# A change to a kernel

A Trainium2 kernel in raw Bass. Each change is traced through the code before it is run; then its result is given, and at the end why.

## The inputs

From the reference program:

~~~python
D_MODEL = 1024
BATCH = 1
SEQ = 2048
DEPTH = 1
HEAD_DIM = 64
RWKV_HEADS = 8
RWKV_WIDTH = RWKV_HEADS * HEAD_DIM
DECAY_LORA = 32
AAA_LORA = 32
ATTN_HEADS = 8
ATTN_WIDTH = ATTN_HEADS * HEAD_DIM
MIX_WIDTH = RWKV_WIDTH + ATTN_WIDTH
Q_RANK = 256
KV_RANK = 128
IDX_HEADS = 4
IDX_DIM = 64
TOPK_MAX = 256
Q_BLOCK = 128
NORM_EPS = 1e-6
LN_EPS = 1e-5
GN_EPS = 64e-5
SHIFT_SIZES = [RWKV_WIDTH, RWKV_WIDTH, RWKV_WIDTH, DECAY_LORA, AAA_LORA]
SHIFT_COLS = sum(SHIFT_SIZES)
IN_SIZES = [SHIFT_COLS, RWKV_WIDTH, Q_RANK, KV_RANK, IDX_DIM, IDX_HEADS, ATTN_WIDTH]
IN_COLS = sum(IN_SIZES)
SHIFT_SPLITS = np.cumsum(SHIFT_SIZES)[:-1].tolist()
IN_SPLITS = np.cumsum(IN_SIZES)[:-1].tolist()
N_MIXERS = 2
N_MEM = 256
MIX_WIDTH_2 = D_MODEL
MEM_HEADS = 4
MEM_WIDTH = MIX_WIDTH_2 // 4
MEM_HEAD_DIM = MEM_WIDTH // MEM_HEADS
MAIN_WIDTH = MIX_WIDTH_2 - MEM_WIDTH
MLA_HEADS = 12
QK_NOPE = 64
QK_ROPE = 32
V_HEAD = MAIN_WIDTH // MLA_HEADS
Q_LORA = (3 * D_MODEL) // 8
def setup_inputs(seed=0):
    out = dict(first_inputs(seed))
    for name, value in second_inputs(seed + 1).items():
        if name != "x":
            out[name + "_2"] = value
    return out
def setup_inputs(seed=0):
    import zlib
    import numpy as np
    out = dict(_drawn_inputs(seed))
    spreads = {}
    factors = {'k_k': 8.0,
     'gn_g': 2.846,
     'gn_b': 7.29,
     'q_norm_g': 6.982,
     'kv_norm_g': 8.0,
     'kidx_g': 7.654,
     'kidx_b': 8.0,
     'norm_g_l0_2': 8.0,
     'q_norm_g_l0_2': 8.0,
     'kv_norm_g_l0_2': 8.0,
     'mem_norm_g_l0_2': 8.0,
     'final_norm_g_2': 2.791}
    for name, (base, spread) in spreads.items():
        noise = np.random.default_rng([zlib.crc32(name.encode()), seed]).standard_normal(out[name].shape)
        drawn = base * np.exp(spread * noise) if base else spread * noise
        out[name] = __import__('jax').numpy.asarray(drawn.astype(out[name].dtype))
    for name, factor in factors.items():
        out[name] = (out[name] * factor).astype(out[name].dtype)
    return out
~~~

## The kernel

This version passes the check below. Parts that the changes do not touch are left out, as marked.

~~~python
import math
from contextlib import ExitStack
import numpy as np
import concourse.bass as bass
from concourse import mybir
F32 = mybir.dt.float32
FR = mybir.dt.float32r
BF16 = mybir.dt.bfloat16
I32 = mybir.dt.int32
ALU = mybir.AluOpType
ACT = mybir.ActivationFunctionType
AX = mybir.AxisListType.X
T = 2048
D = 1024
NT = T // 128
# ... lines 16 to 19 left out
N_EARLY = 4
# ... lines 21 to 33 left out
class Book:
# ... lines 35 to 39 left out
    def close(self):
        self.open = None
# ... lines 42 to 46 left out
        self.name, self.sem, self.by, self.at, self.book = name, sem, by, {}, book
    def up(self, *key):
        if not self.sem.known:
            assert key not in self.at, (self.name, key)
            self.sem.count += self.by
            self.at[key] = self.sem.count
            self.book.note("up", (id(self), key))
        return self.sem.handle, self.by
# ... lines 55 to 58 left out
    def then_inc(self, sem, by):
        return self
def each(ap):
    return math.prod(ap.shape[1:])
class Desk:
# ... lines 64 to 70 left out
    def wait_ge(self, signal, *key):
        if any(isinstance(k, int) and k < 0 for k in key):
            return
        if self.e is None:
            self.book.note("wait", (id(signal), key))
            return
        value = signal.at[key]
        if self.past.get(signal.sem, 0) < value:
            self.past[signal.sem] = value
            self.e.wait_ge(signal.sem.handle, value)
# ... lines 81 to 91 left out
    def dma(self, out, src):
        return self.e.dma_start(out, src) if self.e else self.idle(0.1, "dma")
    def mm(self, out, a, b, start=True, stop=True):
# ... lines 95 to 100 left out
    def act(self, out, src, f, bias=0.0, scale=1.0, acc=None):
        if not self.e:
            table = {ACT.Sqrt: "root", ACT.Exp: "exp", ACT.Tanh: "exp"}.get(f)
            return self.idle(0.1 + 0.00098 * each(out) + (0.19 if acc is not None else 0.0), table)
        if acc is None:
            return self.e.activation(out, src, f, bias=bias, scale=scale)
        return self.e.activation(out, src, f, bias=bias, scale=scale, accum_out=acc)
    def tt(self, out, a, b, op):
        return self.e.tensor_tensor(out, a, b, op) if self.e else self.vector(out)
    def ts(self, out, a, s1, s2, op0, op1=None):
        if not self.e:
            return self.vector(out)
        if op1 is None:
            return self.e.tensor_scalar(out, a, s1, None, op0)
        return self.e.tensor_scalar(out, a, s1, s2, op0, op1)
    def stt(self, out, a, s, b, op0, op1):
        if not self.e:
            return self.vector(out)
        return self.e.scalar_tensor_tensor(out=out, in0=a, scalar=s, in1=b, op0=op0, op1=op1)
# ... lines 120 to 123 left out
    def recip(self, out, a):
        return self.e.reciprocal(out, a) if self.e else self.vector(out, 0.15, 0.0063)
    def reduce(self, out, a, op, negate=False):
        return self.e.tensor_reduce(out, a, AX, op, negate=negate) if self.e else self.vector(a)
# ... lines 128 to 140 left out
class Order:
# ... lines 142 to 144 left out
    def bank(self, k, n=0):
# ... lines 146 to 154 left out
    def settle(self):
        place = {k: n for n, k in enumerate(self.pieces)}
        made = {x[1] for parts in self.books.values() for _, items in parts for x in items if x[0] == "up"}
        lanes = {}
# ... lines 159 to 165 left out
        free, table, at = {e: 0.0 for e in lanes}, {e: "exp" for e in lanes}, {}
# ... lines 167 to 171 left out
        while any(lanes[e] for e in lanes):
# ... lines 173 to 196 left out
            last = t
            for y in items:
                if y[0] == "claim":
                    some = sorted((empty(n), n) for n in range(len(used)) if empty(n) is not None)[:len(y[1])]
# ... lines 201 to 205 left out
            for y in items:
                if y[0] == "op":
# ... lines 208 to 211 left out
                    last = t + (7.0 if y[2] == "dma" else 0.2)
# ... lines 213 to 218 left out
def spread(ap, n):
    return ap.unsqueeze(2).broadcast_to([ap.shape[0], ap.shape[1], n])
# ... lines 221 to 225 left out
def program(nc, A):
    ctx = ExitStack()
    with ctx:
# ... lines 229 to 246 left out
        big = ctx.enter_context(nc.psum_tensor("psum", [128, 4096], F32))
        bank = [big[:, 512 * i:512 * i + 512] for i in range(8)]
        scratch = {}
        for name, shape in (("q", [768, T]), ("sg", [512, T]), ("gaT", [512, T]), ("bon", [512, T]), ("ckvT", [128, T]), ("kidx", [128, T]),
# ... lines 251 to 253 left out
            scratch[name] = nc.dram_tensor("scr_" + name, shape, F32, kind="Internal").ap()
        for name, rows in (("hT", D), ("c2", 640), ("qn", 768), ("qr", 384), ("kn", 768)):
            for part in ("h", "l"):
                scratch[name + part] = nc.dram_tensor(f"scr_{name}{part}", [rows, T], F32, kind="Internal").ap()
        for name, rows in (("krr", 64), ("qm", 256), ("cos", 128), ("sin", 128)):
            scratch[name] = nc.dram_tensor("scr_" + name, [rows, T], F32, kind="Internal").ap()
        scratch["keys"] = nc.dram_tensor("scr_keys", [16, 128, 2, 512], F32, kind="Internal").ap()
        scratch["bias"] = nc.dram_tensor("scr_bias", [N_EARLY, 128, 1024], BF16, kind="Internal").ap()
        scratch["mrow"] = nc.dram_tensor("scr_mrow", [48, 4, 128], F32, kind="Internal").ap()
        def feat(name):
            return scratch[name].rearrange("(k p) t -> p k t", p=128)
# ... lines 265 to 276 left out
        class Stack:
            def __init__(self):
                self.c = ExitStack()
            def sb(self, name, shape, dt=F32):
                return self.c.enter_context(nc.sbuf_tensor(name, shape, dt))
            def two(self, name, shape, dt=F32, n=2):
                return [self.sb(f"{name}{i}", shape, dt) for i in range(n)]
# ... lines 284 to 297 left out
        SA = Stack()
# ... lines 299 to 304 left out
        under = Stack()
# ... lines 306 to 308 left out
        raw = SA.two("raw", [128, 4, 512])
# ... lines 310 to 356 left out
        def weave(weight, *lists):
            marked = []
            for n, x in enumerate(lists):
                at, all_ = 0.0, sum(weight(k) for k in x)
# ... lines 361 to 557 left out
        early.bank = lambda k, e: bank[4 + e]
# ... lines 559 to 666 left out
        def before(k, n=1):
# ... lines 668 to 767 left out
        def pe_a(q):
            q.wait_ge(d_cst)
            for k in q.pieces(turns_a):
# ... lines 771 to 786 left out
                elif what in ("half", "p"):
# ... lines 788 to 791 left out
                    h, wh, wl = xc[c % 2], wah[s % 4], wal[s % 4]
# ... lines 793 to 854 left out
        def act_a(q):
# ... lines 856 to 859 left out
            for k in q.pieces(turns_a):
# ... lines 861 to 925 left out
                elif what == "sum":
# ... lines 927 to 931 left out
                    q.act(rs[:, :], bank[small[k][0]], ACT.Sqrt, bias=eps[:, n // 2:n // 2 + 1],
                          scale=(1.0 / 256, 1.0 / 128, 1.0 / 64)[n]).then_inc(*a_act.up("sqrt", c, n))
# ... lines 934 to 1214 left out
        sb, two = P2.sb, P2.two
# ... lines 1216 to 1253 left out
        bias = two("bias", [128, T], BF16, n=3)
# ... lines 1255 to 1260 left out
        mx = two("mx", [128, 8], n=4)
# ... lines 1262 to 1376 left out
        late.bank = turns_2.bank
# ... lines 1378 to 1471 left out
        def pe_2(q):
            for k in q.pieces(turns_2):
# ... lines 1474 to 1580 left out
                elif what in ("gn0", "gn1", "gn2"):
                    i = k[1]
                    last = {"gn0": "yc", "gn1": "gv", "gn2": "yn"}[what]
# ... lines 1584 to 1662 left out
        def act_2(q):
            for k in q.pieces(turns_2):
# ... lines 1665 to 1697 left out
                elif what == "exp":
                    b, x = k[1:]
                    N = 128 * (nth(b) + 1)
                    for e in range(2):
                        p = Pb[pbuf(x, e)][:, 0:N]
                        q.wait_ge(t_dve, "max", b, x, e)
                        q.act(p, p, ACT.Exp, bias=mx[pbuf(x, e)][:, 4:5],
                              acc=sums(b)[:, 2 * x + e:2 * x + e + 1]).then_inc(*t_act.up("exp", b, x, e))
# ... lines 1706 to 1917 left out
        class Mix:
            def __init__(self, name, source, weight, resid, gain, top):
# ... lines 1920 to 1922 left out
                if top:
# ... lines 1924 to 1931 left out
                    later = two(f"{name}_r", [128, D])
# ... lines 1933 to 1946 left out
                    self.cs = two(f"{name}_cs", [128, 512])
# ... lines 1948 to 1958 stand in the diff
                    self.spare = two(f"{name}_s", [128, 2, 512], FR) + [sb(f"{name}_s2", [128, 2, 512])]
                    self.yh = two(f"{name}_yh", [128, 8, 128], FR)
                    self.yl = two(f"{name}_yl", [128, 8, 128], FR)
                    self.junk = sb(f"{name}_j", [128, D], BF16)
                    self.pad = [sb(f"{name}_pad1", [128, 4608])]
                    self.wh = sb(f"{name}_wh", [128, 8, D], FR)
                    self.wl = sb(f"{name}_wl", [128, 8, D], FR)
                self.ss = sb(f"{name}_ss", [128, 3 * NT])
                if top:
                    self.raw = [x[:, :] for x in self.o + self.g + self.x[1:3]]
                else:
                    self.raw = [x[:, :] for x in self.o[2:3] + self.g + early + self.o[0:1]]
                S.c.close()
                self.top = top
# ... lines 1973 to 1979 stand in the diff
                    order += [("half", last, 0), ("half", last, 1)]
# ... lines 1981 to 1987 stand in the diff
                        order += [("y", n), ("split", n), ("x", n)]
# ... lines 1989 to 2000 stand in the diff
                        if top:
                            order += [("second", n - 1), ("turn", n - 1, 0), ("turn", n - 1, 1), ("keep", n - 1)]
                    if top and n == 13:
# ... lines 2004 to 2012 stand in the diff
                return slice(128 * n, 128 * n + 128)
            def kept(self, i):
                if i < 4:
                    sl = slice(128 * i, 128 * i + 128)
                    return hc[0][:, 0, :, sl], hc[0][:, 1, :, sl]
                return self.hh[i % 2][:, :, :], self.hl[i % 2][:, :, :]
        def weight_upper(q, M, c):
            q.wait_ge(M.d_w[c], c)
# ... lines 2021 to 2027 stand in the diff
                q.wait_ge(e_dve, "y", 2 * i + 1)
            q.wait_ge(M.pe, "mm", i - 2, 1)
            q.act(M.yh[i % 2][:, :, :], M.y[i % 3][:, :, :], ACT.Copy).then_inc(*M.act.up("yh", i))
        def y_lower(q, M, i):
            q.wait_ge(M.act, "yh", i)
# ... lines 2033 to 2038 stand in the diff
                    c = k[1]
                    if c == 6 and M.top:
# ... lines 2041 to 2055 stand in the diff
                    if i == 10 and M.top:
                        q.dma(raw_w[0][:, :, :], A["w_in2"][0]).then_inc(*d_w4[0].up(0))
                elif k[0] == "x":
                    i = k[1]
                    if M.top and i == 0:
                        continue
                    if M.top and i in (1, 2):
                        q.wait_ge(M.dve, "wl", 5 + i)
# ... lines 2064 to 2079 left out
                elif k[0] == "keep" and k[1] > 3:
# ... lines 2081 to 2084 left out
                    q.dma(feat("hTh")[:, :, sl], M.hh[i % 2].bitcast(F32)[:, :, :]).then_inc(*M.d_hh[i % 2].up(i))
                    q.wait_ge(M.dve, "hl", i, 1)
                    q.wait_ge(M.d_hl[i % 2], max(i - 2, 3) if i > 5 else -1)
                    q.dma(feat("hTl")[:, :, sl], M.hl[i % 2].bitcast(F32)[:, :, :]).then_inc(*M.d_hl[i % 2].up(i))
# ... lines 2089 to 2102 left out
            if M.top:
# ... lines 2104 to 2106 left out
                    q.wait_ge(M.d_cs[e], 3)
            for i in range(NT - 3, NT):
# ... lines 2109 to 2127 stand in the diff
                    i, n = k[1], k[2]
                    b = bank[2 * (i % 2) + n]
                    h, l = M.yh[i % 2], M.yl[i % 2]
                    sl = slice(512 * n, 512 * n + 512)
                    q.wait_ge(M.dve, "yl", i)
# ... lines 2133 to 2140 stand in the diff
                    t.then_inc(*M.pe.up("mm", i, n))
                elif k[0] == "turn":
# ... lines 2143 to 2153 left out
        def mix_act(q, M):
            q.dma(M.gf[:, :], M.gain).then_inc(*M.d_g.up())
            if M.top:
                q.dma(M.g2[:, :], A["g_row2"]).then_inc(*M.d_g2.up())
            if M.top:
                q.dma(M.raw[7], M.weight[7]).then_inc(*M.d_w[7].up(7))
            for k in q.pieces(M.order):
                if k[0] == "w":
# ... lines 2162 to 2167 stand in the diff
                    i = k[1]
                    q.wait_ge(M.dve, "o", i, 1)
                    q.wait_ge(M.act, "sq", i - 1)
                    q.act(M.junk[:, :], M.o[i % 3][:, :], ACT.Square, acc=M.ss[:, i:i + 1]).then_inc(*M.act.up("sq", i))
                elif k[0] == "second":
# ... lines 2173 to 2175 left out
                    q.act(M.hjunk[:, :], M.g[i % 3][:, :], ACT.Square, acc=M.hss[:, i:i + 1]).then_inc(*M.act.up("hsq", i))
                elif k[0] == "turn":
# ... lines 2178 to 2181 left out
                    q.act(M.kept(i)[0][:, 4 * j:4 * j + 4, :], quads(bank[4 + (2 * i + j) % 4]), ACT.Copy).then_inc(*M.act.up("hh", i, j))
                elif k[0] == "first4":
                    q.wait_ge(M.dve, "arg", 3, 1)
                    q.wait_ge(d_w4[0], 0)
                    q.act(w4h[0][:, :, :], raw_w[0][:, :, :], ACT.Copy).then_inc(*b_act.up("wh", 0))
# ... lines 2187 to 2191 left out
        def mix_dve(q, M):
            for k in q.pieces(M.order):
# ... lines 2194 to 2205 stand in the diff
                    i, n = k[1], k[2]
                    sl = slice(512 * n, 512 * n + 512)
# ... lines 2208 to 2246 left out
                elif k[0] == "angle" and k[3] == 1:
# ... lines 2248 to 2266 left out
                    q.stt(M.rest[:, :], M.turns[:, :], -c1, M.ang[:, :], ALU.mult, ALU.add).then_inc(*M.dve.up("rest1", c, f))
                    q.wait_ge(M.dve, "rest1", c, f)
                    q.stt(M.rest[:, :], M.turns[:, :], -c2, M.rest[:, :], ALU.mult, ALU.add).then_inc(*M.dve.up("rest2", c, f))
# ... lines 2270 to 2273 left out
                    q.ts(M.rest[:, :], M.rest[:, :], 3.1415925, -3.1415925, ALU.min, ALU.max).then_inc(*M.dve.up("arg", c, f))
        def mix_pool(q, M):
# ... lines 2276 to 2283 stand in the diff
                    q.ts(M.ss[:, NT + i:NT + i + 1], M.ss[:, i:i + 1], 1.0 / D, 1e-6, ALU.mult, ALU.add).then_inc(*M.pool.up("ms", i))
                    q.wait_ge(M.pool, "ms", i)
                    q.tt(M.ss[:, 2 * NT + i:2 * NT + i + 1], M.ss[:, NT + i:NT + i + 1], neghalf[:, 0:1],
                         ALU.pow).then_inc(*M.pool.up("rs", i))
                elif k[0] == "second":
# ... lines 2289 to 2305 left out
        def load_h(q, c):
            sl = chunk(c)
            q.dma(hc[c % 3].bitcast(F32)[:, 0, :, :], feat("hTh")[:, :, sl]).then_inc(*d_h[c % 3].up(c, 0))
            q.dma(hc[c % 3].bitcast(F32)[:, 1, :, :], feat("hTl")[:, :, sl]).then_inc(*d_h[c % 3].up(c, 1))
# ... lines 2310 to 2329 left out
        for half_ in range(2):
# ... lines 2331 to 2343 left out
            at = order_4.index(("p", s0, 2 * half_ + 1))
# ... lines 2345 to 2409 left out
        def pe_4(q):
            for k in order_4:
                if k[0] == "p":
# ... lines 2413 to 2415 left out
                    h, wh, wl = hc[c % 3], w4h[s % 5], w4l[s % 5]
# ... lines 2417 to 2442 left out
        def act_4(q):
            for k in order_4:
# ... lines 2445 to 2486 left out
                elif k[0] == "sum":
# ... lines 2488 to 2492 left out
                    q.act(z4[:, :], bank[5 + n % 2], ACT.Sqrt, bias=half[:, 20:21],
                          scale=1.0 / (256 if g else 384)).then_inc(*b_act.up("sqrt", g, c))
# ... lines 2495 to 2551 left out
        SH = Stack()
# ... lines 2553 to 2560 left out
        krr = SH.two("krr", [64, 512])
        rot1 = SH.two("rot1", [128, 512])
        rot2 = SH.two("rot2", [128, 512])
        eh = SH.two("eh", [128, 512], FR, n=5)
        wqh = SH.sb("wqh", [128, 12, 3, 128], FR)
        wql = SH.sb("wql", [128, 12, 3, 128], FR)
# ... lines 2567 to 2572 stand in the diff
        d_sel = landing("sel")
        SH.c.close()
        P6.c.close()
        H0.c.close()
# ... lines 2577 to 2598 left out
        after = order_h.index(("qr", 3, 1))
# ... lines 2600 to 2650 left out
        def sp_heads(q):
            for k in q.pieces(turns_h):
# ... lines 2653 to 2667 left out
                elif k[0] in ("qn", "qr2", "kn"):
# ... lines 2669 to 2671 left out
                    rows = slice(128 * t, 128 * t + 128)
# ... lines 2673 to 2809 left out
        def dve_heads(q):
            for k in q.pieces(turns_h):
# ... lines 2812 to 2872 left out
                elif what == "mk":
                    j = k[1]
                    q.wait_ge(m_act, "km", j)
                    q.tt(kml[:, j, :], bank[5 + j][:, 0:256], kmh.bitcast(F32)[:, j, :], ALU.subtract).then_inc(*m_dve.up("km", j))
        def pool_heads(q):
            for k in q.pieces(turns_h):
# ... lines 2879 to 2882 left out
                q.ts(mss[:, 2 + i:3 + i], mss[:, i:i + 1], 1.0 / D, 1e-6, ALU.mult, ALU.add).then_inc(*m_pool.up("ms", i))
                q.wait_ge(m_pool, "ms", i)
                q.tt(mss[:, 4 + i:5 + i], mss[:, 2 + i:3 + i], neghalf[:, 0:1], ALU.pow).then_inc(*m_pool.up("rs", i))
        S5 = Stack()
# ... lines 2887 to 2892 left out
        for x, some in (("KNh", KNh), ("KNl", KNl), ("QNl", QNl), ("QRl", QRl), ("QNh", QNh), ("QNl", QNl), ("QRh", QRh), ("QRl", QRl)):
            some.append(S5.sb(f"{x}{len(some)}", [128, 1024], FR))
        PT = S5.two("PT", [128, 4, 512], n=4)
        part5 = S5.two("part", [128, 2, 512])
        all5 = [S5.two(f"all{i}", [128, 2, 512]) for i in range(2)]
        rc5 = S5.sb("rc5", [128, 4, 128])
        Pm = S5.two("Pm", [128, 512])
        PTm = S5.two("PTm", [128, 4, 128])
        mx5 = S5.two("mx5", [128, 8], n=4)
# ... lines 2902 to 2907 stand in the diff
        msc = 0.125
        d_knh, d_knl, d_qnh, d_qnl, d_qrh, d_qrl = (landings("knh", 2), landings("knl", 2), landings("qnh", 3), landings("qnl", 3),
                                                    landings("qrh", 3), landings("qrl", 3))
        d_gat, d_y5, d_qm, d_gam = landings("gat", 2), landings("y5", 2), landings("qm", 2), landings("gam", 2)
        d_neg, d_mrow = landings("neg", 2), landings("mrow", 4)
        q_pe, q_act, q_dve, q_pool = signal("q_pe"), signal("q_act"), signal("q_dve"), signal("q_pool")
        e_pe, e_act, e_dve = signal("e_pe"), signal("e_act"), signal("e_dve")
        NUN = 24
        NST = 8 * NUN
# ... lines 2917 to 2920 left out
        order_5 = [("gat", 0), ("load", 1)]
        passes = passes[16:]
        for g in range(NST + 8):
# ... lines 2924 to 2934 left out
            order_5 += with_row(now[:many - 1])
            if 1 < g < NST + 2:
# ... lines 2937 to 2945 stand in the diff
                if r == 1:
                    order_5.append(("fold", u - 1))
                order_5.append(("acc", g - 2))
            if u and r == 2:
                order_5 += [("half", u - 1, 0), ("half", u - 1, 1)]
        seq_max = [k[1:] for k in firsts] + [k[1:] for k in order_5 if k[0] == "max"]
# ... lines 2952 to 2985 left out
        def zero_row(q, i, a):
            ps = slice(64 * a + 32, 64 * a + 64)
            rows, ones = QRl[i][ps, :].rearrange("p (n t) -> p n t", n=8), rep(one[ps, :], 8)
# ... lines 2989 to 2993 left out
        mix2 = Mix("m2", "y2T", A["w_out2"], scratch["x1"], A["final_g2"], False)
        qmh.append(mix2.spare[0])
        qml.append(mix2.spare[1])
        gam.append(mix2.spare[2])
        done = order_5.index(("acc", NST - 1)) + 1
        end_5 = order_5[done:]
        assert [k[0] for k in end_5] == ["half"] * 2 + ["sum"] + ["rc"] * 4 + ["out"]
# ... lines 3001 to 3012 stand in the diff
            for w in range(2):
                q.dma(scratch["y2T"][64 * h:64 * h + 64, columns(u, w)].rearrange("p (a t) -> p a t", a=4),
                      y5[u % 2][64 * w:64 * w + 64, :, :]).then_inc(*d_y5[u % 2].up(u, w))
        def load_memory(q, m):
            sl = slice(512 * m, 512 * m + 512)
# ... lines 3018 to 3024 stand in the diff
        def sum_pe(q, u):
# ... lines 3026 to 3029 left out
            t.then_inc(*q_pe.up("sum", u))
        def end_dve(q, k):
            u = k[1]
            if k[0] == "rc":
                x = k[2]
                q.wait_ge(q_pe, "sum", u)
                if x == 0:
                    q.wait_ge(q_dve, "y", u - 1)
                q.recip(rc5[:, x, :], bank[6 + u % 2][:, 128 * x:128 * x + 128]).then_inc(*q_dve.up("rc", u, x))
            else:
                q.wait_ge(q_dve, "rc", u, 3)
                q.tt(y5[u % 2][:, :, :], y5[u % 2][:, :, :], rc5[:, :, :], ALU.mult).then_inc(*q_dve.up("y", u))
        def weight_after_heads(q, c):
            p = NST // 2 - 1 if c > 3 else NST // 2 - 2
            q.wait_ge(q_pe, "pv", p, 1)
            q.wait_ge(q_pool, "add", 2 * p + 1)
            weight_lower(q, mix2, c)
        def half_pool(q, u, w):
            a = all5[u % 2][w]
# ... lines 3049 to 3055 stand in the diff
            m, ts_ = i // 4, slice(128 * (i % 4), 128 * (i % 4) + 128)
# ... lines 3057 to 3063 stand in the diff
                        ps = slice(64 * e, 64 * e + 64)
                        t = q.mm(bank[4 + e][:, 0:256], Q[m % 2][ps, j, ts_], K[ps, j, :], x == 0, x == 2)
                t.then_inc(*e_pe.up("s", n))
            elif k[0] == "m2":
                q.wait_ge(e_dve, "p", n)
                if n == 0:
                    q.wait_ge(q_dve, "rc", NUN - 2, 3)
                q.wait_ge(e_act, "x", n - 1)
                for a in range(4):
                    t = q.turn(bank[6][:, 128 * a:128 * a + 128], Pm[n % 2][:, 128 * a:128 * a + 128], ident)
                t.then_inc(*e_pe.up("t", n))
            else:
                q.wait_ge(e_act, "x", n)
                q.wait_ge(e_dve, "y", n - 1)
# ... lines 3078 to 3083 stand in the diff
                        t = q.mm(value_bank(n)[64 * e:64 * e + 64, 0:128], vm[:, a, 128 * j + 64 * e:128 * j + 64 * e + 64],
                                 PTm[n % 2][:, 2 * e + a, :], a == 0, a == 1)
                t.then_inc(*e_pe.up("v", n))
        def memory_act(q, k):
            if k[0] == "mq":
# ... lines 3089 to 3104 stand in the diff
                q.wait_ge(e_pe, "v", n - 2)
                q.act(PTm[n % 2][:, :, :], quads(bank[6]), ACT.Copy).then_inc(*e_act.up("x", n))
        def memory_dve(q, k):
# ... lines 3108 to 3132 stand in the diff
                q.wait_ge(d_gam[m % 2], m)
                if n == 0:
                    q.wait_ge(q_pe, "pv", NST // 2 - 1, 1)
                q.wait_ge(mix2.dve, "yl", i - 3)
                q.stt(mix2.y[i % 3][:, 6 + j, :], value_bank(n)[:, 0:128], 0.5, gam[m % 2][:, j, ts_], ALU.mult,
                      ALU.mult).then_inc(*e_dve.up("y", n))
        def sp_5(q):
            for k in order_5:
# ... lines 3141 to 3156 left out
                    store_heads(q, k[1])
                elif k[0] == "early":
# ... lines 3159 to 3164 stand in the diff
        def max_at(n):
            return (4, 6)[n % 2] if n < 16 else 4
# ... lines 3167 to 3188 left out
        def pe_5(q):
            for k in order_5:
# ... lines 3191 to 3222 left out
                elif what == "pv":
# ... lines 3224 to 3228 left out
                    q.wait_ge(q_act, "exp", 2 * p + 1, 1)
# ... lines 3230 to 3232 left out
                            t = q.mm(bank[6 + u % 2][64 * w:64 * w + 64, :], V[c // 8][:, c % 8, 64 * h:64 * h + 64], PT[(2 * p + w) % 4][:, a, :],
                                     j == 0 and a == 0, j == 3 and a == 3)
# ... lines 3235 to 3241 stand in the diff
                if k[0] == "s":
                    g = k[1]
                    q.wait_ge(q_pe, "pv", g // 2 - 2, 1)
# ... lines 3245 to 3247 left out
                    for e in range(2):
                        q.wait_ge(q_pe, "s", g, e)
                        q.act(PT[g % 4][:, 2 * e:2 * e + 2, :], big[:, 1024 * e:1024 * e + 1024].rearrange("p (a b) -> p a b", a=2), ACT.Exp,
# ... lines 3251 to 3256 stand in the diff
            q.wait_ge(q_pe, "max", v, b, x)
            q.wait_ge(q_dve, "neg", v - 2)
            at = 512 * max_at(num_max[(v, b, x)])
            q.reduce(m8[v % 2][:, 2 * b + x:2 * b + x + 1], big[:, at:at + 1024], ALU.max, True).then_inc(*q_dve.up("max", v, b, x))
            if (b, x) == (3, 1):
# ... lines 3262 to 3264 left out
                q.tt(negm[v % 2][:, :], m[:, :, 0], m[:, :, 1], ALU.min).then_inc(*q_dve.up("neg", v))
        def dve_5(q):
            for k in order_5:
# ... lines 3268 to 3270 left out
                elif what == "acc":
                    g = k[1]
                    u, w = g // 8, g % 2
                    if g % 8 > 1:
                        q.wait_ge(q_pool, "add", g)
                        if g % 8 > 3:
                            q.wait_ge(q_dve, "acc", g - 2)
                        q.tt(all5[u % 2][w][:, :, :], all5[u % 2][w][:, :, :], part5[w][:, :, :], ALU.add).then_inc(*q_dve.up("acc", g))
                elif what == "fold":
                    u = k[1]
                    q.wait_ge(q_pe, "pv", 4 * u + 3, 1)
                    q.wait_ge(d_gat[u % 2], u, 1)
                    q.wait_ge(d_y5[u % 2], u - 2, 1)
# ... lines 3284 to 3291 stand in the diff
            for i in (1, 2):
                for a in range(2):
                    zero_row(q, i, a).then_inc(*q_pool.up("zero", i, a))
                    q.wait_ge(q_pool, "zero", i, a)
            for k in order_5:
                if k[0] == "s":
# ... lines 3298 to 3300 left out
                    q.wait_ge(q_act, "exp", g, 1)
                    if g == 2:
                        q.wait_ge(ended["sp"], 4)
                    if g % 8 < 2:
                        q.wait_ge(q_pe, "sum", u - 2)
                        q.tt(all5[u % 2][w][:, :, :], p[:, 0:2, :], p[:, 2:4, :], ALU.add).then_inc(*q_pool.up("add", g))
                    else:
                        if g % 8 > 3:
                            q.wait_ge(q_dve, "acc", g - 2)
                        elif u:
                            q.wait_ge(q_dve, "acc", 8 * u - 2 + w)
# ... lines 3312 to 3380 left out
def arrange(inp):
# ... lines 3382 to 3420 left out
    low = np.tile(np.stack([g["w_up"][0], g["a_up"][0]], axis=1), (3, 1, 1))
# ... lines 3422 to 3439 left out
def kernel(**inputs):
# ... lines 3441 to 3444 left out
    A = {k: nc.dram_tensor("in_" + k, a.shape, mybir.dt.from_np(a.dtype), kind="ExternalInput").ap()
         for k, a in arrays.items()}
    A["out"] = nc.dram_tensor("out_0", (T, D), F32, kind="ExternalOutput").ap()
# ... lines 3448 to 3450 left out
~~~

## The check

Each version is built for the chip and then run in the instruction-level simulator with its race detector on. The run must end, and the outputs must be finite and agree with the reference within bounds. A version can fail by a data race, a semaphore race, a deadlock, NaN or inf, wrong values, a read of memory that it has not written, or a refusal by the build. The simulator fills memory that was never written with NaN and refuses most reads of bytes that still belong to an earlier tile.

## Change 1, to the kernel above

~~~diff
--- before.py
+++ after.py
@@ -1948,11 +1948,16 @@
                     self.d_g2, self.d_pos, self.d_cs = landing(name + "g2"), landing(name + "pos"), landings(name + "cs", 2)
                     self.d_hh, self.d_hl = landings(name + "hh", 2), landings(name + "hl", 2)
                 else:
-                    self.y = two(f"{name}_y", [128, 8, 128], n=3)
+                    self.gf = sb(f"{name}_g", [128, D])
+                    later = two(f"{name}_y", [128, 8, 128])
                     self.x = two(f"{name}_r", [128, D], n=3)
+                    under = Stack()
+                    under.sb(f"{name}_past", [128, D])
+                    self.first_h = under.sb(f"{name}_fh", [128, 8, 128], FR)
+                    under.c.close()
                     self.o = two(f"{name}_o", [128, D], n=3)
                     self.g = two(f"{name}_q", [128, D], n=3)
-                    self.gf = sb(f"{name}_g", [128, D])
+                    self.y = [sb(f"{name}_y2", [128, 8, 128])] + later
                     under = Stack()
                     early = under.two(f"{name}_e", [128, D], n=3)
                     under.c.close()
@@ -1973,7 +1978,6 @@
                 self.d_g, self.d_w = landing(name + "g"), landings(name + "w", 8)
                 self.d_y, self.d_r, self.d_o = landings(name + "y", 3), landings(name + "r", 3), landings(name + "o", 3)
                 self.pe, self.act, self.dve, self.pool = [signal(f"{name}_{e}") for e in ("pe", "act", "dve", "pool")]
-                self.low = [self.pool if not top and c > 4 else self.dve for c in range(8)]
                 order = []
                 if not top:
                     last = 23
@@ -1981,7 +1985,7 @@
                 def memory(t):
                     some = [("m3", t - 2)] if 1 < t < 2 * NT + 2 else []
                     some += [("m2", t - 1)] if 0 < t < 2 * NT + 1 else []
-                    some += [("m1", t)] if t < 2 * NT else []
+                    some += [("m1", t), ("p", t)] if t < 2 * NT else []
                     return some + ([("mq", (t + 5) // 8)] if t % 8 == 3 and t + 5 < 2 * NT else [])
                 for n in range(NT + 4):
                     if n < NT:
@@ -1989,12 +1993,13 @@
                     if top and n < 4:
                         order += [("w", 2 * n), ("w", 2 * n + 1)]
                     if n == 0 and not top:
-                        order += [("m3", 0)] + memory(3) + [("w", c) for c in range(3, 8)]
+                        order += [("m1", 2), ("p", 2), ("w", 4), ("mm0", 0), ("m2", 2), ("m1", 3), ("p", 3), ("w", 5), ("mm0", 1), ("mq", 1)]
+                        order += memory(4) + [("w", 6), ("w", 7), ("mm0", 2)] + memory(5) + [("mm0", 3)]
                     if n < NT:
                         for x in range(2):
-                            order += ([] if top else memory(2 * n + x + 4)) + [("mm", n, x)]
-                            if not top and (n, x) == (0, 0):
-                                order += [("sum", last)] + [("rc", last, z) for z in range(4)] + [("out", last)]
+                            order += ([] if top or n == 0 else memory(2 * n + x + 4)) + [("mm", n, x)]
+                        if n == 0 and not top:
+                            order += [("sum", last)] + [("rc", last, z) for z in range(4)] + [("out", last)]
                         order.append(("norm", n))
                     if 0 < n <= NT:
                         order += [("store", n - 1)]
@@ -2004,9 +2009,9 @@
                         order += [("first4",)]
                     if top and 4 <= n < 12:
                         order += [("angle", (n - 4) // 2, (n - 4) % 2, x) for x in range(3)]
-                lanes = {"y": "y", "x": "x", "split": "split", "w": "w", "mm": "mm", "norm": "norm", "store": "store", "second": "second",
+                lanes = {"y": "y", "x": "x", "split": "split", "w": "w", "mm": "mm", "mm0": "mm", "norm": "norm", "store": "store", "second": "second",
                          "turn": "turn", "keep": "store", "first4": "first4", "half": "end", "sum": "end", "rc": "end", "out": "end",
-                         "mq": "mq", "m1": "m1", "m2": "m2", "m3": "m3"}
+                         "mq": "mq", "m1": "m1", "m2": "m2", "m3": "m3", "p": "p"}
                 self.order = Order(order, lambda k: lanes.get(k[0], "angle"), as_listed=() if top else ("pe",))
             def rows_of(self, i):
                 n = (i + 4) % NT if self.top else i
@@ -2021,7 +2026,7 @@
             q.act(M.wh[:, c, :], M.raw[c], ACT.Copy).then_inc(*M.act.up("wh", c))
         def weight_lower(q, M, c):
             q.wait_ge(M.act, "wh", c)
-            q.tt(M.wl[:, c, :], M.raw[c], M.wh[:, c, :].bitcast(F32), ALU.subtract).then_inc(*M.low[c].up("wl", c))
+            q.tt(M.wl[:, c, :], M.raw[c], M.wh[:, c, :].bitcast(F32), ALU.subtract).then_inc(*M.dve.up("wl", c))
         def y_upper(q, M, i):
             q.wait_ge(M.d_y[i % 3], i)
             if not M.top:
@@ -2033,6 +2038,20 @@
             q.wait_ge(M.pe, "mm", i - 2, 1)
             q.tt(M.yl[i % 2][:, :, :], M.y[i % 3][:, :, :], M.yh[i % 2].bitcast(F32)[:, :, :],
                  ALU.subtract).then_inc(*M.dve.up("yl", i))
+        def first_parts(M):
+            return (M.yh[0], M.yl[0]) if M.top else (M.first_h, first_l)
+        def rows_upper(q, j):
+            at = slice(6, 8) if j else slice(0, 6)
+            if j:
+                q.wait_ge(e_dve, "y", 1)
+            else:
+                q.wait_ge(mix2.d_y[0], 0)
+            q.act(mix2.first_h[:, at, :], mix2.y[0][:, at, :], ACT.Copy).then_inc(*mix2.act.up("rows", j))
+        def rows_lower(q, j):
+            at = slice(6, 8) if j else slice(0, 6)
+            q.wait_ge(mix2.act, "rows", j)
+            t = q.tt(first_l[:, at, :], mix2.y[0][:, at, :], mix2.first_h.bitcast(F32)[:, at, :], ALU.subtract)
+            t.then_inc(*(mix2.dve.up("yl", 0) if j else mix2.dve.up("rows")))
         def mix_sp(q, M):
             for k in q.pieces(M.order):
                 if k[0] == "w":
@@ -2041,15 +2060,12 @@
                         q.dma(M.raw[c], M.weight[c]).then_inc(*M.d_w[c].up(c))
                 elif k[0] == "y":
                     i = k[1]
-                    if M.top and i < 3:
+                    if M.top and i < 3 or i == 0:
                         continue
                     q.wait_ge(M.dve, "yl", i - 3)
                     if M.top:
                         q.dma(M.y[i % 3][:, :, :], feat(M.source)[:, :, M.rows_of(i)]).then_inc(*M.d_y[i % 3].up(i))
                     else:
-                        if i == 0:
-                            q.wait_ge(d_y5[0], NUN - 2, 1)
-                            q.wait_ge(d_y5[1], NUN - 3, 1)
                         if i == NT // 2:
                             q.wait_ge(d_y5[1], NUN - 1, 1)
                         q.dma(M.y[i % 3][:, 0:6, :], feat(M.source)[:, 0:6, M.rows_of(i)]).then_inc(*M.d_y[i % 3].up(i))
@@ -2109,19 +2125,21 @@
                 q.wait_ge(M.d_o[i % 3], i)
         def mix_pe(q, M):
             for k in q.pieces(M.order):
-                if k[0] == "mm" and k[1] == 0:
-                    x = k[2]
-                    h, l = M.yh[0], M.yl[0]
-                    q.wait_ge(M.dve, "yl", 0)
-                    for c in range(4 * x, 4 * x + 4):
-                        q.wait_ge(M.low[c], "wl", c)
+                if k[0] == "mm0" or M.top and k == ("mm", 0, 0):
+                    h, l = first_parts(M)
+                    if M.top or k[1] == 3:
+                        q.wait_ge(M.dve, "yl", 0)
+                    else:
+                        q.wait_ge(mix2.dve, "rows")
+                    for c in range(8) if M.top else range(2 * k[1], 2 * k[1] + 2):
+                        q.wait_ge(M.dve, "wl", c)
                         last = []
                         for n in range(2):
                             sl = slice(512 * n, 512 * n + 512)
                             q.mm(bank[n], h[:, c, :], M.wh[:, c, sl], c == 0, False)
                             q.mm(bank[n], h[:, c, :], M.wl[:, c, sl], False, False)
                             last.append(q.mm(bank[n], l[:, c, :], M.wh[:, c, sl], False, c == 7))
-                    if x:
+                    if M.top or k[1] == 3:
                         for n in range(2):
                             last[n].then_inc(*M.pe.up("mm", 0, n))
                 elif k[0] == "mm" and k[1]:
@@ -2133,8 +2151,10 @@
                     q.wait_ge(M.dve, "o", i - 2, n)
                     if not M.top and i == 1:
                         q.wait_ge(e_dve, "y", 3 - 2 * n)
+                    if not M.top and (i, n) == (2, 1):
+                        q.wait_ge(e_dve, "y", 5)
                     for c in range(8):
-                        q.wait_ge(M.low[c], "wl", c)
+                        q.wait_ge(M.dve, "wl", c)
                         q.mm(b, h[:, c, :], M.wh[:, c, sl], c == 0, False)
                         q.mm(b, h[:, c, :], M.wl[:, c, sl], False, False)
                         t = q.mm(b, l[:, c, :], M.wh[:, c, sl], False, c == 7)
@@ -2162,6 +2182,8 @@
                     weight_upper(q, M, k[1])
                 elif k[0] in ("mq", "m1", "m2"):
                     memory_act(q, k)
+                elif k == ("split", 0) and not M.top:
+                    rows_upper(q, 1)
                 elif k[0] == "split":
                     y_upper(q, M, k[1])
                 elif k[0] == "norm":
@@ -2194,12 +2216,14 @@
                 if k[0] == "w":
                     if M.top:
                         weight_lower(q, M, k[1])
-                    elif k[1] < 5:
+                    else:
                         weight_after_heads(q, k[1])
-                elif k[0] in ("mq", "m1", "m2", "m3"):
+                elif k[0] in ("mq", "m1", "p", "m3"):
                     memory_dve(q, k)
                 elif k[0] in ("rc", "out"):
                     end_dve(q, k)
+                elif k == ("split", 0) and not M.top:
+                    rows_lower(q, 1)
                 elif k[0] == "split":
                     y_lower(q, M, k[1])
                 elif k[0] == "mm":
@@ -2276,8 +2300,6 @@
             for k in q.pieces(M.order):
                 if k[0] == "half":
                     half_pool(q, *k[1:])
-                elif k[0] == "w" and not M.top and k[1] > 4:
-                    weight_after_heads(q, k[1])
                 elif k[0] == "norm":
                     i = k[1]
                     q.wait_ge(M.act, "sq", i)
@@ -2567,6 +2589,7 @@
         el = SH.two("el", [128, 512], FR, n=5)
         mss = SH.sb("mss", [128, 6])
         sel = SH.sb("sel", [64, 128])
+        SH.sb("past_lower", [128, 896])
         m8 = SH.two("m8", [128, 8])
         negm = SH.two("negm", [128, 4], FR)
         kml = SH.sb("kml", [128, 2, 256], FR)
@@ -2902,6 +2925,7 @@
         qmh = [S5.sb("qmh0", [128, 2, 512], FR)]
         qml = [S5.sb("qml0", [128, 2, 512], FR)]
         gam = [S5.sb("gam0", [128, 2, 512])]
+        first_l = S5.sb("first_l", [128, 8, 128], FR)
         S5.c.close()
         P5.c.close()
         sc = 1.0 / math.sqrt(96.0)
@@ -2937,9 +2961,11 @@
                 order_5.append(("pv", g // 2 - 1, g % 2))
             if u and r == 3:
                 order_5.append(("sum", u - 1))
-            if u and r > 3:
+            if u and u < NUN - 1 and r > 3 or u == NUN and r > 3:
                 order_5.append(("rc", u - 1, r - 4))
-            if u and r == 7:
+            if u == NUN - 1 and r in (4, 5):
+                order_5 += [("rc", u - 1, 2 * r - 8), ("rc", u - 1, 2 * r - 7)]
+            if u and r == (5 if u == NUN - 1 else 7):
                 order_5.append(("out", u - 1))
             order_5 += with_row(now[many - 1:])
             if 1 < g < NST + 2:
@@ -3001,12 +3027,14 @@
         order_5 = order_5[:done]
         order_5.insert(order_5.index(("s", 8 * NUN - 6)), ("early",))
         order_5.insert(order_5.index(("s", NST - 6)) + 1, ("mq", 0))
-        for k, some in ((("s", NST - 3), [("m1", 0)]), (("s", NST - 2), [("m1", 1)]), (("out", NUN - 2), [("m2", 0)]),
-                        (("pv", NST // 2 - 1, 0), [("m2", 1), ("m1", 2)])):
+        for k, some in ((("s", NST - 3), [("m1", 0)]), (("acc", NST - 4), [("p", 0)]), (("s", NST - 2), [("m2", 0), ("m1", 1)]),
+                        (("acc", NST - 3), [("p", 1)]), (("s", NST - 1), [("m2", 1)])):
             at = order_5.index(k) + 1
             order_5[at:at] = some
+        at = order_5.index(("pv", NST // 2 - 1, 1)) + 1
+        order_5[at:at] = [("m3", 0), ("m3", 1)]
         at = order_5.index(("fold", NUN - 1))
-        order_5[at:at] = [("w", c) for c in range(3)]
+        order_5[at:at] = [("rows",)] + [("w", c) for c in range(4)]
         def store_heads(q, u):
             h = u // 2
             q.wait_ge(q_dve, "y", u)
@@ -3018,7 +3046,7 @@
             q.wait_ge(e_pe, "s", 8 * (m - 1) - 1)
             if m == 1:
                 for c in range(4, 7):
-                    q.wait_ge(mix2.low[c], "wl", c)
+                    q.wait_ge(mix2.dve, "wl", c)
             q.dma(qml[m % 2].bitcast(F32)[:, :, :], feat("qm")[:, :, sl]).then_inc(*d_qm[m % 2].up(m))
             q.wait_ge(e_dve, "y", 8 * (m - 1) - 1)
             q.dma(gam[m % 2][:, :, :], feat("gT")[:, 6:8, sl]).then_inc(*d_gam[m % 2].up(m))
@@ -3049,7 +3077,7 @@
             q.wait_ge(q_dve, "acc", 8 * u + 6 + w)
             q.tt(a[:, 0, :], a[:, 0, :], a[:, 1, :], ALU.add).then_inc(*q_pool.up("half", u, w))
         def value_bank(n):
-            return bank[3 - n // 2] if n < 4 else bank[7]
+            return bank[3 - n // 2] if n < 6 else bank[7]
         def memory_pe(q, k):
             n = k[1]
             i, j = divmod(n, 2)
@@ -3057,7 +3085,7 @@
             if k[0] == "m1":
                 if n == 0:
                     q.wait_ge(q_dve, "max", *seq_max[-1])
-                q.wait_ge(e_act, "exp", n - 1)
+                q.wait_ge(e_dve, "p", n - 1)
                 q.wait_ge(e_dve, "qml", m)
                 for x, (Q, K) in enumerate(((qmh, kmh), (qmh, kml), (qml, kmh))):
                     for e in range(2):
@@ -3078,6 +3106,8 @@
                 if n == 0:
                     q.wait_ge(q_act, "exp", NST - 1, 1)
                 if n == 4:
+                    q.wait_ge(mix2.dve, "o", 0, 1)
+                if n == 6:
                     q.wait_ge(q_dve, "rc", NUN - 1, 3)
                 for a in range(2):
                     for e in range(2):
@@ -3089,16 +3119,14 @@
                 m = k[1]
                 q.wait_ge(d_qm[m % 2], m)
                 q.wait_ge(e_pe, "s", 8 * (m - 1) - 1)
-                q.act(qmh[m % 2][:, :, :], qml[m % 2].bitcast(F32)[:, :, :], ACT.Copy).then_inc(*e_act.up("qmh", m))
+                q.act(qmh[m % 2][:, :, :], qml[m % 2].bitcast(F32)[:, :, :], ACT.Copy, scale=msc).then_inc(*e_act.up("qmh", m))
                 return
             n = k[1]
             if k[0] == "m1":
-                p, mx = Pm[n % 2], mx5[n % 4]
+                mx = mx5[n % 4]
                 q.wait_ge(e_dve, "neg", n)
-                q.wait_ge(e_pe, "t", n - 2)
                 for e in range(2):
-                    t = q.act(p[:, 256 * e:256 * e + 256], bank[4 + e][:, 0:256], ACT.Exp, bias=mx[:, 2 + e:3 + e], scale=msc,
-                              acc=mx[:, 4 + e:5 + e])
+                    t = q.act(bank[4 + e][:, 0:256], bank[4 + e][:, 0:256], ACT.Exp, bias=mx[:, e:e + 1], acc=mx[:, 2 + e:3 + e])
                 t.then_inc(*e_act.up("exp", n))
             else:
                 q.wait_ge(e_pe, "t", n)
@@ -3108,25 +3136,25 @@
             if k[0] == "mq":
                 m = k[1]
                 q.wait_ge(e_act, "qmh", m)
-                q.tt(qml[m % 2][:, :, :], qml[m % 2].bitcast(F32)[:, :, :], qmh[m % 2].bitcast(F32)[:, :, :],
-                     ALU.subtract).then_inc(*e_dve.up("qml", m))
+                q.stt(qml[m % 2][:, :, :], qml[m % 2].bitcast(F32)[:, :, :], msc, qmh[m % 2].bitcast(F32)[:, :, :],
+                      ALU.mult, ALU.subtract).then_inc(*e_dve.up("qml", m))
                 return
             n = k[1]
             i, j = divmod(n, 2)
             p, mx = Pm[n % 2], mx5[n % 4]
+            pair = big[:, 2048:3072].rearrange("p (a b) -> p a b", a=2)[:, :, 0:256]
             if k[0] == "m1":
                 q.wait_ge(e_pe, "s", n)
                 q.wait_ge(e_dve, "p", n - 4)
-                q.reduce(mx[:, 0:2], big[:, 2048:3072].rearrange("p (a b) -> p a b", a=2)[:, :, 0:256], ALU.max).then_inc(*e_dve.up("m", n))
-                q.wait_ge(e_dve, "m", n)
-                q.ts(mx[:, 2:4], mx[:, 0:2], -msc, None, ALU.mult).then_inc(*e_dve.up("neg", n))
+                q.reduce(mx[:, 0:2], pair, ALU.max, True).then_inc(*e_dve.up("neg", n))
+            elif k[0] == "p":
+                q.wait_ge(e_act, "exp", n)
+                q.wait_ge(e_pe, "t", n - 2)
+                q.recip(mx[:, 4:6], mx[:, 2:4]).then_inc(*e_dve.up("r", n))
+                q.wait_ge(e_dve, "r", n)
+                q.tt(p.rearrange("p (a b) -> p a b", a=2), pair, spread(mx[:, 4:6], 256), ALU.mult).then_inc(*e_dve.up("p", n))
             elif k[0] == "m2":
-                q.wait_ge(e_act, "exp", n)
-                q.recip(mx[:, 6:8], mx[:, 4:6]).then_inc(*e_dve.up("r", n))
-                q.wait_ge(e_dve, "r", n)
-                for e in range(2):
-                    t = q.ts(p[:, 256 * e:256 * e + 256], p[:, 256 * e:256 * e + 256], mx[:, 6 + e:7 + e], None, ALU.mult)
-                t.then_inc(*e_dve.up("p", n))
+                return
             else:
                 m, ts_ = i // 4, slice(128 * (i % 4), 128 * (i % 4) + 128)
                 q.wait_ge(e_pe, "v", n)
@@ -3159,6 +3187,9 @@
                     q.wait_ge(q_pe, "s", NST - 9, 1)
                     for c in range(7):
                         q.dma(mix2.raw[c], mix2.weight[c]).then_inc(*mix2.d_w[c].up(c))
+            q.wait_ge(d_y5[0], NUN - 2, 1)
+            q.wait_ge(d_y5[1], NUN - 3, 1)
+            q.dma(mix2.y[0][:, 0:6, :], feat("y2T")[:, 0:6, 0:128]).then_inc(*mix2.d_y[0].up(0))
             q.wait_ge(q_pe, "s", NST - 1, 1)
             q.dma(mix2.raw[7], mix2.weight[7]).then_inc(*mix2.d_w[7].up(7))
             q.wait_ge(q_pe, "pv", NST // 2 - 1, 1)
@@ -3235,7 +3266,7 @@
                     t.then_inc(*q_pe.up("pv", p, x))
                 elif what == "sum":
                     sum_pe(q, k[1])
-                elif what in ("m1", "m2"):
+                elif what in ("m1", "m2", "m3"):
                     memory_pe(q, k)
         def act_5(q):
             for k in order_5:
@@ -3251,6 +3282,8 @@
                               scale=sc).then_inc(*q_act.up("exp", g, e))
                 elif k[0] in ("mq", "m1", "m2"):
                     memory_act(q, k)
+                elif k[0] == "rows":
+                    rows_upper(q, 0)
                 elif k[0] == "w":
                     weight_upper(q, mix2, k[1])
         def max_dve(q, v, b, x):
@@ -3284,8 +3317,10 @@
                     q.stt(y5[u % 2][:, :, :], quads(bank[6 + u % 2]), 0.5, gat[u % 2][:, :, :], ALU.mult, ALU.mult).then_inc(*q_dve.up("y0", u))
                 elif what in ("rc", "out"):
                     end_dve(q, k)
-                elif what in ("mq", "m1", "m2"):
+                elif what in ("mq", "m1", "p", "m3"):
                     memory_dve(q, k)
+                elif what == "rows":
+                    rows_lower(q, 0)
                 elif what == "w":
                     weight_after_heads(q, k[1])
         def pool_5(q):
~~~

### Trace

1. The hunks in order.
   - Mix layout: `gf` moves first, `y[0]` moves last, and `first_h` overlays `o[1]`.
   - `low` is removed, so every `wl` increment sits on `dve`.
   - The mix2 order gains `p` and `mm0` entries.
   - `rows_upper` and `rows_lower` split row block 0 in two parts, slots 0:6 and 6:8. Its y load moves to `sp_5`.
   - `mix_pe` gets `mm0` in four parts on banks 0 and 1, plus a wait on `y` 5 for mm (2,1).
   - Pool loses weights 5 to 7.
   - `past_lower` and `first_l` are new SBUF tensors.
   - order_5: `rc`/`out` of unit 22 come earlier, and `m1`, `p`, `m2`, `m3`, `rows` and `w` are inserted.
   - Memory path: `value_bank` uses banks 1 to 3 for n<6, exp is in place in PSUM, `p` normalises into `Pm`, and msc folds into qmh/qml.

2. Layout of mix2. Thirteen 4096-byte slots run gf, y1, y2, x0-2, o0-2, g0-2, y0, and the total is as before. `first_h` follows one slot of padding placed at o0, so it is at o1. The `raw` list is o2, g0-2, early, o0, so no weight lands on o1. The first output write of o1 is for i=1, after `pe mm 1`, which follows the last `mm0` in TensorE's program order. That place closes. What lies beneath gf's slot is decided by lines left out. `first_l` (4096 bytes) and the padding (3584 bytes) likewise depend on unseen bases.

3. Does `mm0` produce the full sum? Parts 0 to 3 take c = 0,1 / 2,3 / 4,5 / 6,7. Start is at c == 0 and stop at c == 7, on banks 0 and 1. Parts 0 to 2 read slots 0 to 5 after `rows`. Part 3 reads 6 and 7 after `yl` 0, which `rows_lower(q, 1)` raises. For `top`, one pass over range(8) stands in for two of four. The sum is complete.

4. Banks of `m3`. n=0,1 use bank 3, n=2,3 bank 2, n=4,5 bank 1. n=1 reuses n=0's columns after `e_dve "y", 0`. Bank 1 holds row 0's second half until `o` (0,1), which n=4 waits for. mm 1 waits for y 3 (bank 2) and y 1 (bank 3). mm (2,1) waits for y 5, and the bank-7 users wait for the last `rc` at n=6. All are covered.

5. In-place exp. ScalarE reads and writes fp32 in banks 4 and 5, which is legal. The bias is the negated maximum of scaled scores, since qmh takes `scale=msc` and qml becomes raw*msc minus qmh. `p` waits for `exp` n and reads one PSUM operand, with the other in SBUF. The next scores wait for `e_dve "p", n - 1`. The Trainium skill's PSUM page allows VectorE only one tensor input from PSUM, and this obeys it. The numbers are sound.

6. Steady order in mix2. memory(6) gives m3 4, m2 5, m1 6, p 6. VectorE does the reduction of m1 6 and then p 6; TensorE's m2 6 comes an entry later, behind p 6. Each wait points backwards in the list, so no cycle forms here.

7. The hand-inserted start in order_5 uses NST = 192. The anchors are: after ("s", 189) m1 0; after ("acc", 188) p 0; after ("s", 190) m2 0 and m1 1; after ("acc", 189) p 1; after ("s", 191) m2 1. Does acc 188 precede s 190? The loop has `if 1 < g < NST + 2:` with `order_5.append(("acc", g - 2))`, so acc 188 is appended in trip g=190, near its end. pv in trip g is pair `g // 2 - 1`, half `g % 2`. For g=190 it is pair 94, whose tiles are 188 and 189. The line appending "s" is in the omitted head of the loop. Nothing printed after that head appends it, so it precedes acc in its trip. With its loop variable as index, which the bounds (s over 0..191, pv over trips 2..193) fit, s 190 is in trip 190.

8. The list around there is then s 189, m1 0, ..., acc 187, ..., s 190, m2 0, m1 1, ..., acc 188, p 0, ..., s 191, m2 1, ..., acc 189, p 1.

9. Walk VectorE, which runs `for k in order_5` directly. At m1 0 it waits for `e_pe "s", 0` and raises `neg` 0. It passes m2 0, which returns at once. At m1 1 it executes `q.wait_ge(e_pe, "s", n)` with n=1. p 0 is after this in its queue.

10. Walk TensorE. After s 190 it meets m2 0, whose first line is `q.wait_ge(e_dve, "p", n)` with n=0. m1 1 is behind that and itself carries `q.wait_ge(e_dve, "p", n - 1)`, again p 0. So `e_pe s 1` cannot rise before `e_dve p 0`.

11. Is there another source for either? `p` 0 is raised only in the `p` branch, and `s` 1 only by TensorE's m1 1. The queues of both engines are in program order; the Trainium skill's TensorE page lets only LDWEIGHTS be pulled ahead, never a matmul with its wait. order_5 has no `pieces` reordering. VectorE waits for s 1, which stands behind p 0, which stands behind VectorE's own wait: a cycle.

12. Could the old version have had it? There m1 1 on TensorE waited for `e_act "exp", 0`, and m2 0 came after ("out", 22) in trip 191, after m1 1. The VectorE work for `p` 0 was in the m2 entry itself. The cycle is therefore new.

13. What escapes it is only an "s" list lagging one trip, in the omitted lines: acc 188 would then precede s 190. Nothing printed shows such a lag, and g serves as the index of acc minus two and of u and r. Earlier "s" entries would keep the cycle.

14. Weighing. Values, banks and the row split hold where they can be seen. The circular wait between VectorE's m1 1 and TensorE's m2 0 is met on every schedule if the loop lists "s" under its own trip, and it comes before any output of the mix. Forecast: the run stops with the engines waiting on each other. The remaining doubt is the unseen position of "s".

Verdict before the run: it deadlocks (chance of passing: 31 in 100).

### Result

The version deadlocked.

~~~text
DeadlockException: Deadlock detected!
simulate(): machine quiescent with 15 timeline(s) still parked — deadlock:
  Core 0: DVE waits for PE, PE waits for DVE.
  Core 0: DVE is stuck at I-18389 (TensorReduce, kernel.py:127): s_d_ar1 (Sem155) is 257 and must be >= 259. PE I-44256 (Matmult, kernel.py:100) would add 1, but comes 4 instructions after I-44252, where PE is stuck; 94 more instructions would add to it.
  Core 0: PE is stuck at I-44252 (EventSemaphore, just before kernel.py:100): s_d_qx0 (Sem157) is 210 and must be >= 213. DVE I-18389 (TensorReduce, kernel.py:127) would add 1, but DVE is stuck at it; 129 more instructions would add to it.
  Core 0: PL is stuck at I-48019 (TensorTensor, ker
~~~

## Trying a fix

Steps 9 to 11 found it. DVE's TensorReduce is `m1` 1: Sem155 stands at 257, `t` 0 makes 258, `s` 1 259. PE stops in `m2` 0 before its transposes: Sem157 lacks `neg` 1, `r` 0 and `p` 0, 210 to 213. Pool's line is cut.

~~~diff
--- before.py
+++ after.py
@@ -3028,6 +3028,6 @@
         order_5.insert(order_5.index(("s", 8 * NUN - 6)), ("early",))
         order_5.insert(order_5.index(("s", NST - 6)) + 1, ("mq", 0))
-        for k, some in ((("s", NST - 3), [("m1", 0)]), (("acc", NST - 4), [("p", 0)]), (("s", NST - 2), [("m2", 0), ("m1", 1)]),
-                        (("acc", NST - 3), [("p", 1)]), (("s", NST - 1), [("m2", 1)])):
+        for k, some in ((("s", NST - 3), [("m1", 0)]), (("acc", NST - 5), [("p", 0)]), (("s", NST - 2), [("m2", 0), ("m1", 1)]),
+                        (("acc", NST - 4), [("p", 1)]), (("s", NST - 1), [("m2", 1)])):
             at = order_5.index(k) + 1
             order_5[at:at] = some
~~~

The list becomes `m1` 0, `p` 0, `m2` 0, `m1` 1, `p` 1, `m2` 1. `p` 0 needs only `exp` 0, and `p` 1 only `exp` 1, both listed earlier; `acc` 187 and 188 do not depend on the memory path. No tile or count is added. What remains is what the deadlock may hide: the bytes beneath `first_h`, `first_l` and the moved `y[0]`, which rest on left-out lines. Passing is more likely than not. Chance of passing: 68 in 100.

The patched version passed the check.

The patch cures the fault: the patched version ends with values in bounds and no race reported, and nothing of the split or the memory path is taken back. It was not run on a chip. The new place of `p` 1 was not tested alone; on the printed lines it waits only for `exp` 1, listed before `acc` 189, and order_5 holds no `m1` 2 at which VectorE would wait ahead of it, so its old place closes no cycle.

## Why change 1 failed

Each engine walks `order_5` as listed, so an entry that waits for the next tile must not stand ahead of the one that the other engine needs for the current tile where that engine reaches the next tile only behind that need. The rule comes from the code; the skill pages state that matmuls keep program order and that VectorE's queue is FIFO. Before the change the scores of tile 1 waited for `exp` 0, not for `p` 0. Neither wait can be met before the other, so a chip would hang too; that is not run.

The trace in hindsight. The forecast was right, and by the real cause. Steps 9 to 11 decided it. The recounts behind them hold: s anchors 189, 190 and 191, acc anchors 188 and 189, and pair 94 for trip 190. In step 12, `("out", NUN - 2)` fell in trip 191, so the earlier order ran m1 1 before m2 0. Step 9 is wrong in one detail: `dve_5` no longer hands `m2` to `memory_dve`, so VectorE skips the entry and never reaches the `return`; its order is the same.

Steps 7, 13 and 14 rested on the left-out lines that append ("s", g). The message settles the lag doubted in step 13: with acc 188 ahead of s 190, this cycle would not have formed. Step 2 left the SBUF beneath `gf` and `first_l` open; the failing run did not settle that, and the patched version passed with the same layout and the race detector on.

To carry over. When one stage of a software pipeline is split into separately anchored list entries, write out each in-order engine's own sequence around the insertion points in the hand-built start. Check there that no engine waits for the next tile ahead of the entry that the other engine needs for the current tile, if that other engine produces the next tile only after its own wait for that entry.
